# A change to a kernel

A Trainium2 kernel in raw Bass. Each change is traced through the code before it is run; then its result is given, and at the end why.

## The inputs

From the reference program:

~~~python
D_MODEL = 1024
BATCH = 1
SEQ = 512
DEPTH = 2
A_HEAD_DIM = 64
A_Q_HEADS = 8
A_KV_HEADS = 2
WINDOW = 128
ROPE_THETA = 10000.0
B_HEADS = 4
B_HEAD_DIM = 128
B_CONV = 4
B_CHUNK = 64
LRU_WIDTH = D_MODEL
LRU_BLOCKS = 4
LRU_CONV = 4
LRU_C = 8.0
D_FF = 4 * D_MODEL
A_Q_W = A_Q_HEADS * A_HEAD_DIM
A_KV_W = A_KV_HEADS * A_HEAD_DIM
B_W = B_HEADS * B_HEAD_DIM
HYB_SPLITS = (A_Q_W, A_KV_W, A_KV_W, 3 * B_W, B_W, B_HEADS, B_HEADS)
HYB_PROJ = A_Q_W + 2 * A_KV_W + 4 * B_W + 2 * B_HEADS
MIX_W = A_Q_W + B_W
N_HYB = (DEPTH + 1) // 2
N_REC = DEPTH // 2
DN_ALPHA = (2 * DEPTH) ** 0.25
DN_BETA = (8 * DEPTH) ** -0.25
LN_EPS = 1e-5
NORM_EPS = 1e-6
HEAD_DIM = 64
A_GROUPS = ((128, 1), (512, 4), (2048, 16))
A_HEADS_PER_GROUP = 4
A_HEADS = A_HEADS_PER_GROUP * len(A_GROUPS)
A_WIDTH = A_HEADS * HEAD_DIM
B_HEADS_2 = D_MODEL // HEAD_DIM
B_WIDTH = B_HEADS_2 * HEAD_DIM
N_A = DEPTH // 2
N_B = DEPTH - N_A
D_FF_2 = 2816
CONV_W = 3
ROPE_DIM = HEAD_DIM // 4
BLK = 128
def setup_inputs(seed=0):
    out = dict(first_inputs(seed))
    for name, value in second_inputs(seed + 1).items():
        if name != "x":
            out[name + "_2"] = value
    return out
def setup_inputs(seed=0):
    import zlib
    import numpy as np
    out = dict(_drawn_inputs(seed))
    spreads = {}
    factors = {'hyb_sinks': 26.336,
     'hyb_a_log': 3.104,
     'hyb_norm_w': 23.337,
     'rec_b_a': 51.386,
     'rec_b_x': 8.0,
     'conv_b_2': 4.932}
    for name, (base, spread) in spreads.items():
        noise = np.random.default_rng([zlib.crc32(name.encode()), seed]).standard_normal(out[name].shape)
        drawn = base * np.exp(spread * noise) if base else spread * noise
        out[name] = __import__('jax').numpy.asarray(drawn.astype(out[name].dtype))
    for name, factor in factors.items():
        out[name] = (out[name] * factor).astype(out[name].dtype)
    return out
~~~

## The kernel

This version passes the check below. Parts that the changes do not touch are left out, as marked.

~~~python
import numpy as np
import concourse.bass as bass
from concourse import mybir
from contextlib import ExitStack
from itertools import chain
F = mybir.dt.float32
R = mybir.dt.float32r
B16 = mybir.dt.bfloat16
ACT = mybir.ActivationFunctionType
ALU = mybir.AluOpType
AXX = mybir.AxisListType.X
T = 512
# ... lines 13 to 17 left out
    ("rcw", 32), ("rcb", 8), ("rba", 8), ("rbx", 8), ("lam", 8),
    ("bf", 1), ("fcw", 264), ("fcb", 88),
]
VEC_AT = {}
_n = 0
for _name, _k in VEC_SIZES:
    VEC_AT[_name] = _n
    _n += _k
# ... lines 26 to 32 stand in the diff
    for name, k in parts:
        out[name] = (at, k)
        at += k
    return out, at
QKV_ORDER = [0, 1, 12, 13, 2, 9, 14, 15, 10, 11, 16, 17, 3, 4, 5, 6, 7, 8]
HYB_ORDER = [1, 2, 3, 0] + list(range(4, 17)) + [21, 22] + list(range(17, 21))
KVF_ORDER = [0, 1, 2, 3, 4, 11, 12, 5, 6, 13, 14, 7, 8, 15, 16, 9, 10]
PARTS = (8, 8, 6)
# ... lines 41 to 72 left out
    def at(self, key, by=1):
        self.n += by
        self.value[key] = self.n
        return self.sem, by
    def at_all(self, keys):
        self.n += len(keys)
        for key in keys:
# ... lines 80 to 84 left out
    def wait_ge(self, signal, key):
        if self.e is COUNT:
            return
        value = signal.value[key]
        if self.met.get(signal, 0) < value:
            self.met[signal] = value
            self.e.wait_ge(signal.sem, value)
class Count:
    def then_inc(self, sem, by):
        return self
# ... lines 95 to 100 left out
def build_program(nc, D):
    with ExitStack() as ctx:
        def sb(name, shape, dt=F):
            return ctx.enter_context(nc.sbuf_tensor(name, shape, dt))
        signals = []
        def signal(name):
            signals.append(Signal(ctx.enter_context(nc.semaphore("s_" + name))))
# ... lines 108 to 128 left out
        ident, ones, onesd = cst["ident"], cst["ones"], cst["onesd"]
# ... lines 130 to 134 left out
        at0, n0 = places(C0)
        at2, n2 = places(C2)
        def vec(name, i=0, n=1, lo=0, hi=128):
            a = VEC_AT[name] + i
            return VEC[lo:hi, a:a + n]
        def c_of(base, at, name, lo=0, hi=128):
            a, k = at[name]
            return base[lo:hi, a:a + k]
        def c0(name, lo=0, hi=128):
            return c_of(Yf, at0, name, lo, hi)
        def c2(name, lo=0, hi=128):
            return c_of(ARf[:, 18 * T:], at2, name, lo, hi)
# ... lines 147 to 157 left out
        for u, (name, at, kb) in enumerate(PLAN):
# ... lines 159 to 184 left out
        def split_lo(dve, upto):
            for u in range(dve.units, min(upto, len(PLAN))):
                n, s = PLAN[u][2] * 128, u % NW
                dve.wait_ge(w_hi, u)
                if u == GATE_UNIT:
                    gate, cut = gate_cut(s)
                    dve.e.tensor_tensor(cut[:, :, 64:100], gate[:, :, 0:36], f32(cut[:, :, 0:36]), ALU.subtract).then_inc(*w_lo.at(u))
                    continue
                dve.e.tensor_tensor(WL[:, s, 0:n], RAW[:, s, 0:n], f32(WH[:, s, 0:n]), ALU.subtract).then_inc(*w_lo.at(u))
# ... lines 194 to 377 left out
        def rstd_act(act, out, var, scale, eps, own):
            act.e.activation(out, var, ACT.Ln, bias=eps, scale=scale).then_inc(*act_own.at(own))
# ... lines 380 to 393 left out
        def stats_end_dve(dve, n, v):
# ... lines 395 to 397 left out
            dve.e.tensor_tensor(S2[:, h], PS[b][:, h], S1[:, h], ALU.subtract).then_inc(*dve_own.at(("var", n, v)))
# ... lines 399 to 411 left out
        def center_dve(dve, n, i, v):
# ... lines 413 to 416 left out
            dve.e.tensor_tensor(TM[:, 3 + i % 3, h], X[:, i, h], PS[b][:, h], ALU.subtract).then_inc(*ln_c.at((n, i, v)))
        def layer_norm_dve(dve, n, v, between):
            stage, h = LN[n][3], HALF[v]
            for i in range(11):
# ... lines 421 to 423 left out
                if 0 <= m:
                    dve.wait_ge(x_hi, input_key(stage, m, v))
                    dve.wait_ge(x_norm, (n, m, v))
                    if n < 3:
                        dve.e.tensor_tensor(XL[:, m, h], X[:, m, h], f32(XH[:, m, h]), ALU.subtract).then_inc(*x_lo.at(input_key(stage, m, v)))
                    else:
                        dve.e.scalar_tensor_tensor(XL[:, m, h], X[:, m, h], vec("ng", m), f32(XH[:, m, h]),
                                                   ALU.mult, ALU.subtract).then_inc(*x_lo.at(input_key(stage, m, v)))
# ... lines 432 to 439 left out
        def layer_norm_act(act, n, v, between):
            name, l, _, stage = LN[n]
            h = HALF[v]
            for m in range(8):
# ... lines 444 to 446 left out
                if n < 3:
                    input_free(act, stage, v)
                    act.e.activation(XH[:, m, h], t, ACT.Identity, bias=b, scale=g).then_inc(*x_hi.at(input_key(stage, m, v)))
                act.e.activation(X[:, m, h], t, ACT.Identity, bias=b, scale=g).then_inc(*x_norm.at((n, m, v)))
                if n == 3:
                    input_free(act, stage, v)
                    act.wait_ge(x_norm, (n, m, v))
                    act.e.activation(XH[:, m, h], X[:, m, h], ACT.Copy, scale=vec("ng", m)).then_inc(*x_hi.at(input_key(stage, m, v)))
# ... lines 455 to 503 left out
        def rms_add_on_dve(dve, n, v, between):
            h = HALF[v]
            gi, gj, stage = ADD_ON[n]
            def low(i):
                m = i - 2
                if m >= 0:
                    dve.wait_ge(x_hi, input_key(stage, m, v))
                    dve.e.scalar_tensor_tensor(XL[:, m, h], X[:, m, h], vec("ng", gj + m), f32(XH[:, m, h]),
                                               ALU.mult, ALU.subtract).then_inc(*x_lo.at(input_key(stage, m, v)))
                between(i)
            rms_add_dve(dve, n, v, gi, low)
        def rms_add_on_act(act, n, v, between):
            _, gj, stage = ADD_ON[n]
            for m in range(8):
                act.wait_ge(*X_ADDED[n][v][m])
                input_free(act, stage, v)
                act.e.activation(XH[:, m, HALF[v]], X[:, m, HALF[v]], ACT.Copy, scale=vec("ng", gj + m)).then_inc(*x_hi.at(input_key(stage, m, v)))
# ... lines 521 to 620 left out
        def start_pool(pool):
# ... lines 622 to 624 left out
            pool.e.dma_start(CST[:, :], D["small"]).then_inc(*c_cst.at(0, 16))
            pool.e.dma_start(Yf[:, 0:n0], D["c0"]).then_inc(*c_c0.at(0, 16))
# ... lines 627 to 642 left out
        def start_dve(dve):
            dve.e.memset(EPS5, 1e-5)
            dve.e.memset(EPS6, 1e-6).then_inc(*eps_set.at(0))
            def x(m):
                dve.wait_ge(x_hi, ("hyb", m))
                dve.e.tensor_tensor(XL[:, m, :], X[:, m, :], f32(XH[:, m, :]), ALU.subtract).then_inc(*x_lo.at(("hyb", m)))
            def weights(u, i):
                h = HALVES[i]
                dve.wait_ge(w_hi if i else half_hi, u)
                dve.e.tensor_tensor(WL[:, u, h], RAW[:, u, h], f32(WH[:, u, h]), ALU.subtract).then_inc(*(w_lo if i else half_lo).at(u))
# ... lines 653 to 664 left out
        def conv_act(act, key, dst, ps, w, taps, first, u):
            act.wait_ge(unit_done, u)
            act.e.activation(dst, ps, ACT.Identity, bias=first, scale=w(taps - 1)).then_inc(*cv_act.at(key))
# ... lines 668 to 675 left out
        def softplus_act(act, own, out, x, tmp, ready):
# ... lines 677 to 681 left out
            act.e.activation(u, u, ACT.Exp, scale=-1.0).then_inc(*gate_act.at((own, "exp")))
# ... lines 683 to 719 left out
        def rope_act(act, key, u, b, dst, scale, view=lambda bank: bank):
            act.wait_ge(unit_done, u)
            act.e.activation(dst, view(PS[b][:, :]), ACT.Copy, scale=scale).then_inc(*rp_in.at(key))
        def rope_pool(pool, key, dst, cos, turned=rp_rot):
            pool.wait_ge(turned, key)
            pool.e.tensor_tensor(dst, dst, cos, ALU.mult).then_inc(*rp_cos.at(key))
# ... lines 726 to 728 left out
        def rope_dve(dve, key, dst, sin, tmp, turned=rp_rot):
            dve.wait_ge(turned, key)
            dve.e.tensor_tensor(tmp, tmp, sin, ALU.mult).then_inc(*rp_sin.at(key))
# ... lines 732 to 809 left out
        def mlp_dve(dve, l, take):
            w1, w2 = UNIT[f"w1_{l}"], UNIT[f"w2_{l}"]
            for what, q in MLP_PARTS:
                o = 16 * (q % 2)
                for m in range(8):
                    if what == "up":
# ... lines 816 to 820 left out
                        dve.e.tensor_tensor(H[:, o + 8 + m, :], h, f32(H[:, o + m, :]), ALU.subtract).then_inc(*h_lo.at((l, q, m)))
# ... lines 822 to 880 left out
        def ffn_act(act, l, n):
# ... lines 882 to 891 left out
            for what, q in FFN_PARTS:
                if what == "up":
                    for m in range(PARTS[q]):
                        for s in range(2):
# ... lines 896 to 903 left out
                            act.e.activation(pair[s], TM[:, 6 + s, :], ACT.Identity, bias=vec("fcb", 44 * l + blk),
                                             scale=vec("fcw", 132 * l + 3 * blk + 2)).then_inc(*f_a.at((l, q, m, s)))
# ... lines 906 to 921 left out
        def ffn_dve(dve, l, n, take):
# ... lines 923 to 932 left out
            def finish(q, m):
# ... lines 934 to 940 left out
                dve.e.tensor_tensor(H[:, o + 8 + m, :], g, f32(H[:, o + m, :]), ALU.subtract).then_inc(*h_lo.at((l, "f", q, m)))
# ... lines 942 to 1068 left out
        slide = Yf[:, 3328:3456].bitcast(B16)
# ... lines 1070 to 1077 left out
        def turn_sp(sp, r):
# ... lines 1079 to 1083 left out
            for q in range(4):
                mine, other = slice(32 * q, 32 * q + 32), slice(32 * (q ^ 1), 32 * (q ^ 1) + 32)
                sp.e.dma_start(hyb_tmp(r)[mine, :], QKA[r][other, :]).then_inc(*hyb_turn[r % 2].at(("hyb", r) if q == 3 else ("part", r, q), 16))
# ... lines 1087 to 1156 left out
        def hybrid_in_act(act):
# ... lines 1158 to 1171 left out
            for i in range(12):
# ... lines 1173 to 1177 left out
                if i == 3:
                    act.wait_ge(gate_dve, "beta row")
# ... lines 1180 to 1192 left out
            act.e.activation(PICK, c0("sel"), ACT.Copy).then_inc(*act_own.at("pick"))
            act.e.activation(slide, c0("slide"), ACT.Copy).then_inc(*act_own.at("slide"))
            def finish(m):
# ... lines 1196 to 1201 left out
                act.e.activation(rs, rs, ACT.Exp, scale=-0.5).then_inc(*nm_rs.at(m))
# ... lines 1203 to 1241 left out
        def hybrid_in_dve(dve):
# ... lines 1243 to 1256 left out
            for i in range(12):
                split_for(split_lo, dve, us, i + 1, 2)
                if i == 3:
                    dve.wait_ge(ev_act, us[3])
                    dve.e.tensor_tensor(BR[0:4, :], PS[6][0:4, :], GATES[0:4, :], ALU.add).then_inc(*gate_dve.at("beta row"))
                    dve.e.scalar_tensor_tensor(GROW[0], PS[6][32:36, :], vec("dtb", 0, 1, 32, 36), GATES[32:36, :],
                                               ALU.add, ALU.add).then_inc(*gate_dve.at("decay row"))
# ... lines 1264 to 1270 left out
            def pieces(key, out, at, row, rest, piece, ready):
# ... lines 1272 to 1274 left out
                dve.e.tensor_copy(out[p0:p0 + 4, :], row).then_inc(*dve_own.at((key, "piece 0")))
                yield
                dve.wait_ge(dve_own, (key, "piece 0"))
                dve.e.tensor_tensor(rest, row, out[p0:p0 + 4, :], ALU.subtract).then_inc(*dve_own.at((key, "rest 0")))
# ... lines 1279 to 1284 left out
                dve.e.tensor_tensor(rest, rest, piece, ALU.subtract).then_inc(*dve_own.at((key, "rest 1")))
# ... lines 1286 to 1340 left out
        def window_pe(pe):
            def scores(s):
                j, n = WIN[s]
                k0, nk = win_keys(s)
                pe.wait_ge(act_own, "slide")
                pe.wait_ge(rp_out, ("hyb", 1 + j))
                for hp in range(2):
# ... lines 1348 to 1351 left out
                    pe.e.matmul(PS[4 + hp][:, 0:nk], identb, slide[:, 256 - nk:256], start=True, stop=False)
                for hp in range(2):
                    lo = 64 * hp
                    pe.e.matmul(PS[4 + hp][:, 0:nk], QA[j][lo:lo + 64, 128 * n:128 * n + 128], KA[lo:lo + 64, 128 * k0:128 * n + 128],
                                start=False, stop=True).then_inc(*at_s.at((s, hp)))
            def turn(s):
# ... lines 1358 to 1361 left out
                for hp in range(2):
                    pe.wait_ge(at_n, (s, hp))
                    for x in range(win_keys(s)[1] // 128):
                        at = 256 * hp + 128 * x
                        mm = pe.e.transpose(PS[6][:, at:at + 128], win_p(s, hp)[:, 128 * x:128 * x + 128], ident)
                mm.then_inc(*at_t.at(s))
            def out(s):
# ... lines 1369 to 1377 left out
                for x in range(nk // 128):
                    for hp in range(2):
                        lo = 64 * hp
                        mm = pe.e.matmul(PS[7][lo:lo + 64, 128 * n:128 * n + 128], VA[:, 128 * (k0 + x) + lo:128 * (k0 + x) + lo + 64],
# ... lines 1382 to 1391 left out
        def window_dve(dve):
            for i in range(len(WIN) + 3):
                if i == 2:
                    rope_dve(dve, ("hyb", 4), QKA[4], c0("sin"), hyb_tmp(4), hyb_turn[0])
# ... lines 1396 to 1413 left out
                if 0 <= i - 3 and WIN[i - 3][1] == 3:
                    j = WIN[i - 3][0]
                    dve.wait_ge(x_hi, ("hwo", j))
                    dve.e.tensor_tensor(XL[:, j, :], QA[j], f32(XH[:, j, :]), ALU.subtract).then_inc(*x_lo.at(("hwo", j)))
                yield
        def window_act(act):
            for i in range(len(WIN) + 3):
                if 0 <= i - 1 < len(WIN):
                    s = i - 1
                    act.wait_ge(at_r, (s, "1/l"))
                    for hp in range(2):
                        act.e.activation(win_p(s, hp), win_p(s, hp), ACT.Copy, scale=win_cols(s, 4)[:, hp:hp + 1]).then_inc(*at_n.at((s, hp)))
# ... lines 1426 to 1454 left out
        bgcol = COL[:, 64:80].rearrange("p (c h) -> p c h", c=4)
        spare = [sl(24 + i) for i in range(8)] + [TM[:, 5, :], TM[:, 6, :], TM[:, 7, :], Y[:, 7, :]]
        def by4(t):
            return t.rearrange("p (c i) -> p c i", c=4)
        def each(m):
            return m[:, None, :].broadcast_to([128, 4, 128])
        def along(v, h):
            return v[:, :, h:h + 1].broadcast_to([128, 4, 128])
# ... lines 1463 to 1474 stand in the diff
        KB = [sl(22), sl(23), TM[:, 2, :], TM[:, 3, :]]
        def delta_gates_pe(pe, h):
            for key, b, rows in (("g", 4, GP), ("b", 5, BP)):
                claim(pe, b)
                pe.wait_ge(act_own, "pick")
                pe.wait_ge(hyb_pieces, key)
                pe.e.matmul(PS[b][:, :], PICK[:, 128 * h:128 * h + 128], rows, start=True, stop=True).then_inc(*d_pe[h].at(key))
            pe.until[4], pe.until[5] = [(d_act[h], "gl")], [(d_dve[h], "kb")]
        def delta_gates_act(act, h):
            _, _, _, _, _, _, d_, _, f_ = delta_tiles(h)
            gl, kt = COL[:, 80 + 4 * h:84 + 4 * h], COL[:, 100 + 4 * h:104 + 4 * h]
            act.wait_ge(d_dve[h], "d0")
            act.e.activation(f_, PS[4][:, :], ACT.Exp).then_inc(*d_act[h].at("eg"))
# ... lines 1488 to 1491 left out
        def delta_gates_dve(dve, h):
# ... lines 1493 to 1496 left out
            dve.e.tensor_tensor(kt, PS[4][:, 127:T:128], gcol[:, :, h], ALU.subtract)
            dve.e.tensor_tensor(by4(d_), by4(PS[4][:, :]), along(gcol, h), ALU.subtract).then_inc(*d_dve[h].at("d0"))
# ... lines 1499 to 1502 left out
        def delta_gates_pool(pool, h):
            _, _, _, _, _, _, d_, e_, _ = delta_tiles(h)
            pool.wait_ge(d_act[h], "dc")
            pool.e.tensor_tensor(by4(d_), by4(d_), each(c0("mi")), ALU.mult).then_inc(*d_pool[h].at("m1"))
            pool.wait_ge(d_pool[h], "m1")
            pool.e.tensor_tensor(by4(e_), by4(d_), each(c0("ms")), ALU.mult).then_inc(*d_pool[h].at("m2"))
        def delta_pe(pe, h):
            P, Q, K, V, a_, c_, d_, e_, f_ = delta_tiles(h)
            did, dve, act, pool = d_pe[h], d_dve[h], d_act[h], d_pool[h]
            def four(key, a, b):
                for gs in CH:
                    mm = pe.e.matmul(P[:, gs], a[:, gs], b[:, gs], start=True, stop=True)
                mm.then_inc(*did.at(key))
            def turn(key, a):
# ... lines 1517 to 1531 stand in the diff
            pe.wait_ge(dve, "kb")
            pe.wait_ge(dve, "qk")
            four("kk", K, KB[h])
            yield
            pe.wait_ge(dve, "at")
            turn("tk", K)
            yield
# ... lines 1539 to 1563 stand in the diff
            pe.wait_ge(pool, "ka")
            pe.wait_ge(act, "fd")
            pe.wait_ge(dve, ("T", 6))
            four("w", a_, f_)
            yield
            for c, gs in enumerate(CH):
                so, sn, vn = delta_state(a_, c)
                pe.wait_ge(dve, ("oc", c - 1) if c else "nw")
                mm = pe.e.matmul(P[:, 0:128], f_[:, gs], V[:, gs], start=True, stop=c == 0)
                if c:
                    pe.wait_ge(dve, ("S", c - 1))
                    mm = pe.e.matmul(P[:, 0:128], c_[:, gs], so, start=False, stop=True)
# ... lines 1576 to 1578 left out
                if c:
                    pe.e.matmul(P[:, 256:384], so, Q[:, gs], start=True, stop=False)
                mm = pe.e.matmul(P[:, 256:384], vn, d_[:, gs], start=c == 0, stop=True)
                if c < 3:
                    pe.wait_ge(pool, "kl")
                    mm = pe.e.matmul(P[:, 128:256], e_[:, gs], vn, start=True, stop=True)
# ... lines 1585 to 1587 left out
            pe.wait_ge(act, "sq")
            pe.e.matmul(P, ones, a_, start=True, stop=True).then_inc(*did.at("n"))
            pe.until[h] = [(act, "ln")]
            yield
        def delta_act(act, h):
            P, Q, K, V, a_, c_, d_, e_, f_ = delta_tiles(h)
            pe, did, dve, pool = d_pe[h], d_act[h], d_dve[h], d_pool[h]
            yield
# ... lines 1596 to 1611 stand in the diff
            yield
            act.wait_ge(pe, "n")
            act.e.activation(c_, P, ACT.Ln, bias=EPS6, scale=1.0 / 128).then_inc(*did.at("ln"))
            act.wait_ge(did, "ln")
            act.e.activation(c_, c_, ACT.Exp, scale=-0.5).then_inc(*did.at("rs"))
        def delta_dve(dve, h):
            P, Q, K, V, a_, c_, d_, e_, f_ = delta_tiles(h)
            pe, act, did, pool = d_pe[h], d_act[h], d_dve[h], d_pool[h]
            gl = COL[:, 80 + 4 * h:84 + 4 * h]
            dve.wait_ge(pe, "kq")
            dve.wait_ge(pool, "m2")
            dve.e.tensor_tensor(d_, P, d_, ALU.mult).then_inc(*did.at("qk"))
            yield
            dve.wait_ge(pe, "kk")
            dve.e.tensor_tensor(c_, P, e_, ALU.mult).then_inc(*did.at("at"))
            yield
# ... lines 1628 to 1666 stand in the diff
            yield
            for c, gs in enumerate(CH):
                so, sn, vn = delta_state(a_, c)
                dve.wait_ge(pe, ("u", c))
                dve.e.tensor_copy(vn, P[:, 0:128]).then_inc(*did.at(("v", c)))
                yield
                dve.wait_ge(pe, ("o", c))
                if c == 0:
                    dve.e.tensor_copy(sn, P[:, 128:256]).then_inc(*did.at(("S", c)))
                elif c < 3:
                    dve.wait_ge(act, "gl")
                    dve.wait_ge(did, ("S", c - 1))
                    dve.e.scalar_tensor_tensor(sn, so, gl[:, c:c + 1], P[:, 128:256], ALU.mult, ALU.add).then_inc(*did.at(("S", c)))
                dve.e.tensor_copy(Q[:, gs], P[:, 256:384]).then_inc(*did.at(("oc", c)))
# ... lines 1681 to 1685 left out
            dve.e.scalar_tensor_tensor(e_, e_, vec("hnw"), c_, ALU.mult, ALU.mult).then_inc(*did.at("y"))
            dve.wait_ge(did, "y")
            dve.e.tensor_copy(XH[:, 4 + h, :], e_).then_inc(*did.at("hi"))
            dve.wait_ge(did, "hi")
            dve.e.tensor_tensor(XL[:, 4 + h, :], e_, f32(XH[:, 4 + h, :]), ALU.subtract).then_inc(*x_lo.at(("hwo", 4 + h)))
        def delta_pool(pool, h):
            P, Q, K, V, a_, c_, d_, e_, f_ = delta_tiles(h)
            pe, act, dve, did = d_pe[h], d_act[h], d_dve[h], d_pool[h]
            pool.wait_ge(act, "eg")
            pool.wait_ge(pe, "kq")
            pool.e.tensor_tensor(Q, Q, f_, ALU.mult).then_inc(*did.at("qg"))
# ... lines 1697 to 1703 stand in the diff
            for _ in range(11):
                yield
            pool.wait_ge(pe, ("s", 6))
            pool.wait_ge(act, "kc")
            pool.e.tensor_tensor(by4(a_), by4(K), along(bgcol, h), ALU.mult).then_inc(*did.at("ka"))
            pool.wait_ge(act, "kt")
            pool.wait_ge(act, "fd")
            kt = COL[:, 100 + 4 * h:104 + 4 * h]
            pool.e.tensor_tensor(by4(e_), by4(K), kt[:, :, None].broadcast_to([128, 4, 128]), ALU.mult).then_inc(*did.at("kl"))
# ... lines 1713 to 1717 left out
            pool.e.tensor_tensor(e_, Q, Z[h], ALU.mult).then_inc(*did.at("gated"))
# ... lines 1719 to 1747 left out
        def hybrid_mix_pool(pool):
# ... lines 1749 to 1753 left out
            rope_pool(pool, ("hyb", 4), QKA[4], c0("cos"), hyb_turn[0])
# ... lines 1755 to 1762 left out
        def recurrent_pe(pe):
# ... lines 1764 to 1770 left out
            for half in range(2):
                for which in range(2):
                    u = rwg[2 * half + which]
                    pe.wait_ge(w_lo, u)
                    for mo in range(4):
                        m, b = 4 * half + mo, i % 4
                        claim(pe, b)
                        for k in range(2):
                            kk = 2 * (m // 2) + k
                            pe.wait_ge(g_x, kk)
                            mm = three(pe, PS[b][:, :], u, 2 * mo + k, H[:, 16 + kk, :], H[:, 24 + kk, :], k == 0, k == 1)
                        if mo == 3:
# ... lines 1783 to 1790 left out
        def recurrent_act(act):
# ... lines 1792 to 1800 left out
            for half in range(2):
                for which in range(2):
                    u = rwg[2 * half + which]
                    if i:
                        split_hi(act, u + AHEAD)
                    for mo in range(4):
                        m, b = 4 * half + mo, i % 4
# ... lines 1808 to 1810 left out
                        if mo == 3:
# ... lines 1812 to 1820 left out
            def decay(m):
# ... lines 1822 to 1824 left out
                act.e.activation(RB[m], RA[m], ACT.Tanh, scale=P8[:, m:m + 1]).then_inc(*r_t.at(m))
                act.e.activation(RA[m], RA[m], ACT.Exp, scale=NL[:, m:m + 1]).then_inc(*r_a.at(m))
# ... lines 1827 to 1869 left out
        def x_split_dve(dve, m):
            dve.wait_ge(x_hi, ("gate", m))
            dve.e.tensor_tensor(H[:, 24 + m, :], XR[m], f32(H[:, 16 + m, :]), ALU.subtract).then_inc(*g_x.at(m))
        def recurrent_dve(dve):
# ... lines 1874 to 1904 left out
            def low(m):
                dve.wait_ge(x_hi, ("rwo", m))
                dve.e.tensor_tensor(REC_LO[m], XR[m], f32(REC_HI[m]), ALU.subtract).then_inc(*x_lo.at(("rwo", m)))
# ... lines 1908 to 1945 left out
        LG, LEAST, SUM = [sl(i)[0:4, :] for i in (22, 23, 10)], DK[0][0:4, :], DK[1][0:4, :]
# ... lines 1947 to 1996 left out
        def dil_scores_pe(pe, d):
            jb, ns = DIL[d]
            blocks, width = dil_blocks(d)
# ... lines 2000 to 2015 left out
            for i, (n, cols, q, k, k0) in enumerate(blocks):
                for hp in range(2):
                    lo = 64 * hp
# ... lines 2019 to 2147 left out
        def dil_exp_act(act, d):
            blocks, _ = dil_blocks(d)
# ... lines 2150 to 2165 left out
        def dilated_in_act(act):
            us0 = UNIT["qkv"]
            for i, (us, banks, what, jb) in enumerate(QKV_UNITS):
# ... lines 2169 to 2174 left out
                elif what == "v":
# ... lines 2176 to 2184 left out
                    if jb == 3:
# ... lines 2186 to 2193 left out
                        for g in range(3):
                            act.e.activation(WG[g], (c2("cos", 0, 36), c2("sin", 0, 36), DK[5][0:36, :])[g], ACT.Copy, scale=0.0).then_inc(*dl_g.at(("zero", g)))
# ... lines 2196 to 2212 left out
        def dil_max_dve(dve, d):
            jb, ns = DIL[d]
            blocks, width = dil_blocks(d)
# ... lines 2216 to 2223 left out
        def dilated_in_dve(dve):
            us0, sin = UNIT["qkv"], c2("sin")
# ... lines 2226 to 2230 left out
            def rope_sin(i):
# ... lines 2232 to 2234 left out
                dve.e.tensor_tensor(beside4(tmp, jb), beside4(tmp, jb), apart(sin, jb), ALU.mult).then_inc(*rp_sin.at(key))
# ... lines 2236 to 2244 left out
            def first_three():
# ... lines 2246 to 2248 left out
                dve.e.tensor_tensor(sin, sin, RQ, ALU.mult).then_inc(*dve_own.at("sin / rms"))
                dve.wait_ge(dve_own, "sin / rms")
# ... lines 2251 to 2253 left out
                dve.wait_ge(pool_own, "cos / rms")
                dve.e.tensor_tensor(rotated(what, jb), rotated(what, jb), c2("cos"), ALU.mult).then_inc(*rp_cosd.at(("dil", what, jb)))
# ... lines 2256 to 2294 left out
        def dil_shift_dve(dve):
# ... lines 2296 to 2304 left out
            for g in range(3):
                dve.e.tensor_tensor(LG[g].rearrange("p (i r) -> p i r", r=4), least, by_token(PS[4 + g], g),
                                    ALU.subtract).then_inc(*dl_r.at(("shift", g)))
        def dil_sums_dve(dve):
            total = SUM.rearrange("p (i r) -> p i r", r=4)
            part = LEAST.rearrange("p (i r) -> p i r", r=4)
# ... lines 2311 to 2320 left out
        def dil_weights_act(act):
# ... lines 2322 to 2324 left out
            act.e.activation(LEAST, LEAST, ACT.Exp, scale=-1.0).then_inc(*act_own.at("1/sum"))
            for g in range(3):
                act.wait_ge(dl_r, ("weight", g))
                act.wait_ge(dl_g, ("zero", g))
# ... lines 2329 to 2337 left out
        def dil_rest_dve(dve):
            for g in range(3):
                dve.wait_ge(dl_g, ("high", g))
                dve.e.tensor_tensor(WG[g][32:36, :], LG[g], f32(WG[g][0:4, :]), ALU.subtract).then_inc(*dl_low.at(g))
# ... lines 2342 to 2344 left out
        def dilated_in_pool(pool):
            pool.wait_ge(c_c2, 0)
            pool.wait_ge(st_r, ("ln", "x"))
            pool.e.tensor_tensor(c2("cos"), c2("cos"), RQ, ALU.mult).then_inc(*pool_own.at("cos / rms"))
            pool.wait_ge(pool_own, "cos / rms")
# ... lines 2350 to 2352 left out
        def dilated_mix_pe(pe):
            pe.until[4], pe.until[5], pe.until[6] = [[(dl_r, ("sum", g))] for g in range(3)]
            ahead = beside(pe, UNIT["woa"][:3], OUT_BANKS["woa"], XHS[:6], XLS[:6], ready_of("woa", 6))
            for jb in range(6):
# ... lines 2357 to 2364 left out
                for d in [d for d in range(8) if DIL[d][0] == jb]:
                    for n, cols, q, k, k0 in dil_blocks(d)[0]:
                        nb = (cols.stop - cols.start) // 128
                        for x in range(nb):
                            for hp in range(2):
                                lo = 64 * hp
# ... lines 2371 to 2399 left out
        def dilated_mix_dve(dve):
            for jb in range(6):
# ... lines 2402 to 2405 left out
                dve.e.tensor_tensor(XL[:, jb, :], DQ[jb], f32(XH[:, jb, :]), ALU.subtract).then_inc(*x_lo.at(("woa", jb)))
# ... lines 2407 to 2438 left out
        def fox_scores_pe(pe, s):
            jb, n = FOX[s]
            nk = 128 * (n + 1)
            for hp in range(2):
                lo = 64 * hp
# ... lines 2444 to 2455 left out
            for hp in range(2):
                lo = 64 * hp
# ... lines 2458 to 2470 left out
        def fox_out_pe(pe, jb, ns):
# ... lines 2472 to 2477 left out
            for n in ns:
                s = 4 * jb + n
                for x in range(n + 1):
                    for hp in range(2):
                        lo = 64 * hp
# ... lines 2483 to 2624 left out
        def fox_rest_dve(dve, jb):
            dve.wait_ge(x_hi, ("wob", jb))
            dve.e.tensor_tensor(OUT_LO[jb], FQ[jb], f32(OUT_HI[jb]), ALU.subtract).then_inc(*x_lo.at(("wob", jb)))
        def gate_pieces_dve(dve):
# ... lines 2629 to 2633 left out
            for i in range(3):
                dve.e.tensor_copy(PIECE[:, i, :], CR).then_inc(*gate_dve.at(("piece", i)))
                dve.wait_ge(gate_dve, ("piece", i))
                if i < 2:
                    dve.e.tensor_tensor(CR, CR, PIECE[:, i, :], ALU.subtract).then_inc(*gate_dve.at(("rest", i)))
                    dve.wait_ge(gate_dve, ("rest", i))
        def fox_in_dve(dve):
# ... lines 2641 to 2649 left out
            for m in range(8):
# ... lines 2651 to 2654 left out
                dve.e.tensor_tensor(XL[:, m, :], GAINED[m], f32(XH[:, m, :]), ALU.subtract).then_inc(*x_lo.at(("kvf", m)))
# ... lines 2656 to 2877 left out
        block = ctx.enter_context(nc.Block())
        @block.sync
        def _(eng):
            sync_engine(lane(eng))
        @block.tensor
        def _(eng):
            tensor_engine(lane(eng))
        @block.scalar
        def _(eng):
            scalar_engine(lane(eng))
        @block.vector
        def _(eng):
            vector_engine(lane(eng))
        @block.gpsimd
        def _(eng):
            gpsimd_engine(lane(eng))
def shape_constants():
    f = np.float32
    idx = np.arange(128)
    small = np.zeros((4, 128, 128), f)
    small[0] = np.eye(128)
    small[1] = 1.0 / 1024
    small[2] = 1.0
    NEG = -1e30
    small[3] = np.where(idx[None, :] <= idx[:, None], 0, NEG)
    small = small.transpose(1, 0, 2).reshape(128, -1)
    def tables(half, theta):
        inv = (f(theta) ** (-np.arange(half, dtype=f) / f(half))).astype(f)
        ang = (np.arange(T, dtype=f)[:, None] * inv[None, :]).astype(f)
        cos, sin = np.ones((64, T), f), np.zeros((64, T), f)
        for k in range(2 * half):
            cos[k] = np.cos(ang[:, k % half])
            sin[k] = np.sin(ang[:, k % half]) * (-1 if k < half else 1)
        return np.tile(cos, (2, 1)), np.tile(sin, (2, 1))
    q, k = idx[:, None], idx[None, :]
    k2 = np.arange(256)[None, :]
    dist = q + 128 - k2
    slide = np.where((dist >= 0) & (dist < 128), 0, NEG).astype(f)
    dil1 = np.where((dist >= 0) & (dist <= 128), 0, NEG).astype(f)
    dil3 = np.where((k <= q) & ((q - k) % 4 == 0), 0, NEG).astype(f)
# ... lines 2918 to 2929 stand in the diff
    sel2 = np.zeros((128, 2, 128), f)
    for h in range(4):
        sel[h, h, :] = 1
        sel[32 + h, h, :] = 1
        sel[64 + h, h, :] = 1
        for lo in (0, 32):
            sel2[lo + h, h // 2, 64 * (h % 2):64 * (h % 2) + 64] = 1
    cos, sin = tables(32, 10000.0)
    c0 = dict(cos=cos, sin=sin, mi=mi, ms=ms, lv=lv, idc=idc, sel=sel.reshape(128, -1), slide=slide)
    cos, sin = tables(8, 500000.0)
    c2 = dict(cos=cos, sin=sin, dil1=dil1, dil3=dil3, sel2=sel2.reshape(128, -1))
    return small, *(np.ascontiguousarray(np.concatenate([c[n] for n, _ in parts], 1), dtype=f)
                    for c, parts in ((c0, C0), (c2, C2)))
def kernel(**inputs):
# ... lines 2944 to 2947 left out
    I = {k: _np.asarray(v) for k, v in inputs.items()}
    f = _np.float32
    def units(w, kb=8):
        K, N = w.shape
# ... lines 2952 to 2961 left out
    small = _np.zeros((1024, 128), w.dtype)
    small[:, 0:4] = be
    small[:, 32:36] = al
    order = [h for j in range(4) for h in (j, 4 + j)]
    qa = qa.reshape(1024, 8, 64)[:, order].reshape(1024, 512)
    A["hyb"] = units(_np.concatenate([small, qkv, z, qa, ka, va], axis=1))
# ... lines 2968 to 2979 left out
    for w in (I["rec_w_a"][0], I["rec_w_x"][0]):
        a = w.reshape(4, 2, 128, 2, 128).transpose(0, 3, 2, 1, 4).reshape(2, 4, 128, 256)
        g.append(a.transpose(0, 2, 1, 3).reshape(2, 128, 1024))
# ... lines 2983 to 2995 left out
    def at(v, lo):
        out = _np.zeros((128, 1), f)
        out[lo:lo + v.shape[0], 0] = v
        return out
    V = dict(
# ... lines 3001 to 3009 left out
    A["small"], A["c0"], A["c2"] = shape_constants()
# ... lines 3011 to 3019 left out
~~~

## The check

Each version is built for the chip and then run in the instruction-level simulator with its race detector on. The run must end, and the outputs must be finite and agree with the reference within bounds. A version can fail by a data race, a semaphore race, a deadlock, NaN or inf, wrong values, a read of memory that it has not written, or a refusal by the build. The simulator fills memory that was never written with NaN and refuses most reads of bytes that still belong to an earlier tile.

## Change 1, to the kernel above

~~~diff
--- before.py
+++ after.py
@@ -26,7 +26,7 @@
 NVEC = _n
 SMALL = ["ident", "onesd", "ones", "causal"]
 SWAP8 = [i ^ 8 if i < 16 else i for i in range(32)]
-C0 = [("cos", 512), ("sin", 512), ("mi", 128), ("ms", 128), ("lv", 384), ("idc", 64), ("sel", 512), ("slide", 256)]
+C0 = [("cos", 512), ("sin", 512), ("mi", 128), ("ms", 128), ("lv", 160), ("idc", 32), ("sel", 512), ("slide", 256)]
 C2 = [("cos", 512), ("sin", 512), ("dil1", 256), ("dil3", 128), ("sel2", 256)]
 def places(parts):
     at, out = 0, {}
@@ -1463,12 +1463,13 @@
         def delta_tiles(h):
             d_, e_, f_ = spare[3 * h:3 * h + 3]
             return PS[h][:, :], QKV[h], QKV[4 + h], QKV[8 + h], XF[:, 4 + h, :], XF[:, 12 + h, :], d_, e_, f_
-        def blocks(t, half=0):
-            return t[:, 256 * half:256 * half + 256]
-        def by64(t):
-            return t.rearrange("p (c i) -> p c i", c=4)
+        QUARTERS = (0, 32, 64, 96)
+        def small(t, part=0):
+            return t[:, 128 * part:128 * part + 128]
         def level(l):
-            return c0("lv")[:, 64 * l:64 * l + 64][:, None, :].broadcast_to([128, 4, 64])
+            return c0("lv")[:, 32 * l:32 * l + 32][:, None, :].broadcast_to([128, 4, 32])
+        def pairs(t):
+            return by4(t[:, 256:512])
         def delta_state(a_, c):
             return (a_[:, 128 * (c % 2):128 * (c % 2) + 128], a_[:, 128 * ((c + 1) % 2):128 * ((c + 1) % 2) + 128],
                     a_[:, 256 + 128 * (c % 2):384 + 128 * (c % 2)])
@@ -1517,15 +1518,15 @@
                 for gs in CH:
                     mm = pe.e.transpose(P[:, gs], a[:, gs], ident)
                 mm.then_inc(*did.at(key))
-            def halves(key, a, b):
+            def quarters(key, a, b):
                 for c in range(4):
-                    for lo in (0, 64):
-                        mm = pe.e.matmul(P[lo:lo + 64, 64 * c:64 * c + 64], a(c, lo), b(c, lo), start=True, stop=True)
+                    for lo in QUARTERS:
+                        mm = pe.e.matmul(P[lo:lo + 32, 32 * c:32 * c + 32], a(c, lo), b(c, lo), start=True, stop=True)
                 mm.then_inc(*did.at(key))
-            def block(t, half=0):
-                return lambda c, lo: t[lo:lo + 64, 256 * half + 64 * c:256 * half + 64 * c + 64]
+            def block(t, part=0):
+                return lambda c, lo: t[lo:lo + 32, 128 * part + 32 * c:128 * part + 32 * c + 32]
             def decays(c, lo):
-                return c_[lo:lo + 64, 128 * c + lo:128 * c + lo + 64]
+                return c_[lo:lo + 32, 128 * c + lo:128 * c + lo + 32]
             claim(pe, h)
             four("kq", K, Q)
             yield
@@ -1539,25 +1540,42 @@
             pe.wait_ge(act, "kc")
             turn("tv", V)
             yield
-            for lv in range(1, 6):
+            pe.wait_ge(dve, "vb")
+            quarters(("y", 0), decays, lambda c, lo: ident[lo:lo + 32, lo:lo + 32])
+            yield
+            for lv in range(1, 5):
                 pe.wait_ge(dve, ("T", lv - 1))
-                halves(("y", lv), decays, block(e_))
+                quarters(("y", lv), decays, block(e_))
                 yield
                 pe.wait_ge(dve, ("y", lv))
-                halves(("t", lv), block(e_, 1), block(a_))
-                yield
-                if lv == 5:
-                    pe.wait_ge(dve, ("Tt", lv))
-                    halves(("s", lv), block(a_), block(e_, 1))
-                    yield
+                quarters(("t", lv), block(e_, 1), block(a_))
+                yield
+            pe.wait_ge(dve, ("T", 4))
+            for c in range(4):
+                for lo in (0, 64):
+                    mm = pe.e.matmul(P[lo + 32:lo + 64, 32 * c:32 * c + 32], c_[lo:lo + 32, 128 * c + lo + 32:128 * c + lo + 64],
+                                     block(e_)(c, lo), start=True, stop=True)
+            mm.then_inc(*did.at(("y", 5)))
+            yield
+            pe.wait_ge(dve, ("y", 5))
+            for c in range(4):
+                for lo in (0, 64):
+                    pe.e.matmul(P[lo:lo + 32, 128 + 32 * c:160 + 32 * c], block(a_)(c, lo + 32), block(e_, 1)(c, lo + 32), start=True, stop=True)
+                mm = pe.e.matmul(P[32:64, 128 + 32 * c:160 + 32 * c], block(e_, 1)(c, 32), block(a_)(c, 32), start=True, stop=True)
+            mm.then_inc(*did.at(("s", 5)))
+            yield
+            pe.wait_ge(act, "f2")
             pe.wait_ge(dve, ("T", 5))
             for c in range(4):
-                mm = pe.e.matmul(P[64:128, 64 * c:64 * c + 64], c_[0:64, 128 * c + 64:128 * c + 128], block(e_)(c, 0), start=True, stop=True)
+                mm = pe.e.matmul(P[64:128, 256 + 64 * c:320 + 64 * c], c_[0:64, 128 * c + 64:128 * c + 128], pairs(e_)[0:64, c, :],
+                                 start=True, stop=True)
             mm.then_inc(*did.at(("y", 6)))
             yield
+            pe.wait_ge(act, "fd")
             pe.wait_ge(dve, ("y", 6))
             for c in range(4):
-                mm = pe.e.matmul(P[0:64, 64 * c:64 * c + 64], block(a_)(c, 64), block(e_, 1)(c, 64), start=True, stop=True)
+                mm = pe.e.matmul(P[0:64, 64 * c:64 * c + 64], a_[64:128, 64 * c:64 * c + 64], f_[64:128, 128 * c + 64:128 * c + 128],
+                                 start=True, stop=True)
             mm.then_inc(*did.at(("s", 6)))
             yield
             pe.wait_ge(pool, "qg")
@@ -1596,16 +1614,17 @@
             yield
             act.wait_ge(pe, "tk")
             act.e.activation(K, P, ACT.Copy).then_inc(*did.at("kc"))
-            yield
-            yield
             for _ in range(11):
                 yield
-            act.wait_ge(dve, ("T", 5))
+            act.wait_ge(dve, ("T", 4))
             act.wait_ge(pool, "zero")
-            for lo in (0, 64):
-                fd = act.e.activation(by4(f_[lo:lo + 64, :])[:, :, lo:lo + 64], by64(blocks(e_, 1)[lo:lo + 64, :]), ACT.Copy)
-            fd.then_inc(*did.at("fd"))
-            for _ in range(2 + 1 + 8):
+            for lo in QUARTERS:
+                act.e.activation(by4(f_[lo:lo + 32, :])[:, :, lo:lo + 32], by4(small(e_, 1)[lo:lo + 32, :]), ACT.Copy)
+            yield
+            act.wait_ge(pe, ("s", 5))
+            act.e.activation(by4(f_[64:96, :])[:, :, 96:128], by4(P[64:96, 128:256]), ACT.Copy, scale=-1.0).then_inc(*did.at("f2"))
+            act.e.activation(by4(f_[0:32, :])[:, :, 32:64], by4(P[0:32, 128:256]), ACT.Copy, scale=-1.0).then_inc(*did.at("fd"))
+            for _ in range(1 + 2 + 1 + 8):
                 yield
             act.wait_ge(dve, ("oc", 3))
             act.e.activation(a_, Q, ACT.Square).then_inc(*did.at("sq"))
@@ -1628,39 +1647,40 @@
             yield
             dve.wait_ge(pe, "tv")
             dve.e.tensor_tensor(by4(V), by4(P), along(bcol, h), ALU.mult).then_inc(*did.at("vb"))
-            dve.wait_ge(did, "at")
-            for lo in (0, 64):
-                mo = dve.e.tensor_tensor(by64(blocks(a_, 1)[lo:lo + 64, :]), by4(c_[lo:lo + 64, :])[:, :, lo:lo + 64],
-                                         level(0)[lo:lo + 64], ALU.mult)
-            mo.then_inc(*did.at("pairs"))
-            dve.wait_ge(did, "pairs")
-            dve.e.tensor_tensor(by64(blocks(e_, 1)), c0("idc")[:, None, :].broadcast_to([128, 4, 64]), by64(blocks(a_, 1)),
-                                ALU.subtract).then_inc(*did.at("T0"))
-            dve.wait_ge(did, "T0")
-            dve.e.transpose(blocks(e_), blocks(e_, 1)).then_inc(*did.at(("T", 0)))
-            yield
-            for lv in range(1, 6):
+            yield
+            dve.wait_ge(pe, ("y", 0))
+            dve.e.tensor_tensor(by4(small(a_)), by4(small(P)), level(0), ALU.mult).then_inc(*did.at(("y", 0)))
+            dve.wait_ge(did, ("y", 0))
+            dve.e.tensor_tensor(by4(small(e_)), c0("idc")[:, None, :].broadcast_to([128, 4, 32]), by4(small(a_)),
+                                ALU.subtract).then_inc(*did.at(("Tt", 0)))
+            dve.wait_ge(did, ("Tt", 0))
+            dve.e.transpose(small(e_, 1), small(e_)).then_inc(*did.at(("T", 0)))
+            yield
+            for lv in range(1, 5):
                 dve.wait_ge(pe, ("y", lv))
-                dve.e.tensor_tensor(by64(blocks(a_)), by64(P[:, 0:256]), level(lv), ALU.mult).then_inc(*did.at(("y", lv)))
+                dve.e.tensor_tensor(by4(small(a_)), by4(small(P)), level(lv), ALU.mult).then_inc(*did.at(("y", lv)))
                 yield
                 dve.wait_ge(pe, ("t", lv))
                 dve.wait_ge(did, ("T", lv - 1))
-                dve.e.tensor_tensor(blocks(e_), blocks(e_), P[:, 0:256], ALU.subtract).then_inc(*did.at(("Tt", lv)))
-                if lv < 5:
-                    dve.wait_ge(did, ("Tt", lv))
-                    dve.e.transpose(blocks(e_, 1), blocks(e_)).then_inc(*did.at(("T", lv)))
-                    yield
-                    continue
-                yield
-                dve.wait_ge(pe, ("s", lv))
-                dve.e.tensor_tensor(blocks(e_, 1), blocks(e_, 1), P[:, 0:256], ALU.subtract).then_inc(*did.at(("T", lv)))
-                yield
+                dve.e.tensor_tensor(small(e_), small(e_), small(P), ALU.subtract).then_inc(*did.at(("Tt", lv)))
+                dve.wait_ge(did, ("Tt", lv))
+                dve.e.transpose(small(e_, 1), small(e_)).then_inc(*did.at(("T", lv)))
+                yield
+            dve.wait_ge(pool, "zero")
+            for lo in (0, 32):
+                dve.e.tensor_copy(pairs(e_)[lo:lo + 32, :, lo:lo + 32], by4(small(e_))[lo:lo + 32])
+            dve.wait_ge(pe, ("y", 5))
+            dve.e.tensor_copy(small(a_), small(P)).then_inc(*did.at(("y", 5)))
+            yield
+            dve.wait_ge(pe, ("s", 5))
+            dve.e.tensor_scalar(pairs(e_)[32:64, :, 0:32], by4(small(P, 1))[32:64], -1.0, None, ALU.mult).then_inc(*did.at(("T", 5)))
+            yield
             dve.wait_ge(pe, ("y", 6))
-            dve.e.tensor_copy(a_[64:128, 0:256], P[64:128, 0:256]).then_inc(*did.at(("y", 6)))
+            dve.e.tensor_copy(a_[64:128, 0:256], P[64:128, 256:512]).then_inc(*did.at(("y", 6)))
             yield
             dve.wait_ge(pe, ("s", 6))
-            dve.wait_ge(pool, "zero")
-            dve.e.tensor_scalar(by4(f_[0:64, :])[:, :, 64:128], by64(P[0:64, 0:256]), -1.0, None, ALU.mult).then_inc(*did.at(("T", 6)))
+            dve.wait_ge(act, "fd")
+            dve.e.tensor_scalar(by4(f_[0:64, :])[:, :, 64:128], by4(P[0:64, 0:256]), -1.0, None, ALU.mult).then_inc(*did.at(("T", 6)))
             yield
             dve.wait_ge(pe, "w")
             dve.e.tensor_scalar(c_, P, -1.0, None, ALU.mult).then_inc(*did.at("nw"))
@@ -1697,7 +1717,9 @@
             yield
             yield
             pool.wait_ge(did, "qg")
-            pool.e.memset(f_, 0.0).then_inc(*did.at("zero"))
+            pool.e.memset(f_, 0.0)
+            pool.wait_ge(dve, "at")
+            pool.e.memset(e_[0:32, 256:512], 0.0).then_inc(*did.at("zero"))
             yield
             yield
             yield
@@ -2918,12 +2940,11 @@
     j, i = q, k
     mi = (i >= j).astype(f)
     ms = (i > j).astype(f)
-    row, col = idx[:, None] % 64, np.arange(64)[None, :]
+    row, col = idx[:, None] % 32, np.arange(32)[None, :]
     lv = []
-    for l in range(6):
-        j, i = (row, col) if l == 0 else (col, row)
+    for l in range(5):
         b = 1 << l
-        lv.append(((i // (2 * b) == j // (2 * b)) & (i // b % 2 == 1) & (j // b % 2 == 0)).astype(f))
+        lv.append(((row // (2 * b) == col // (2 * b)) & (row // b % 2 == 1) & (col // b % 2 == 0)).astype(f))
     lv = np.concatenate(lv, 1)
     idc = (row == col).astype(f)
     sel = np.zeros((128, 4, 128), f)
~~~

### Trace

1. The hunks, in order.
- `C0`: `lv` goes from 384 to 160 columns and `idc` from 64 to 32; `sel` and `slide` move down inside `Yf`.
- Helpers: `QUARTERS`, `small` (128 columns), `level` (32 wide), `pairs` (columns 256:512 as 4×64).
- `quarters`, `block`, `decays`: 32×32 matmuls into `P` = `PS[h]` at partitions 0, 32, 64, 96.
- `delta_pe`: new `("y",0)`, levels 1 to 4, new `("y",5)` and `("s",5)`, `("y",6)` into `P[64:128, 256:512]`, `("s",6)` reads `f_`.
- `delta_act`: four copies into `f_`, new key `"f2"`, `"fd"` moved, yields changed.
- `delta_dve`: new level chain in `small(e_)`, `small(e_,1)`, `small(a_)`; `pairs(e_)` is built.
- `delta_pool`: extra memset of `e_[0:32, 256:512]` behind `wait_ge(dve, "at")`.
- `shape_constants`: five 32-wide masks, 32-wide `idc`.

2. Constants. The total is 512+512+128+128+160+32+512+256 = 2240, down from 2496. `lv` is 5×32 = 160 and `level(4)` reads 128:160. The bf16 `slide` at `Yf[:, 3328:3456]` lies above both totals. No overlap arises.

3. Yields. The driver of these generators is left out. PE from `"tv"` to `("y",6)`: formerly 1+10+1 = 12, now 1+1+8+1+1 = 12. DVE from `"vb"` to `("y",6)`: formerly 1+8+3 = 12, now 1+1+8+1+1 = 12. ACT after `"kc"`: formerly 2+11+11 = 24, now 11+1+12 = 24. PE issues `("s",5)` after 4+1+8+1 = 14 yields; ACT waits on it after 2+11+1 = 14, taking one yield in the unprinted line before the ACT hunk. The counts agree.

4. `("y",0)` on PE. It writes `P[lo:lo+32, 0:128]` after `wait_ge(dve, "vb")`, the key of the last DVE read of `P`. That key comes after `"at"` on the same semaphore, so `c_` is written. `ident[lo:lo+32, lo:lo+32]` starts on the same partition as `decays(c, lo)` and the output. The Trainium skill, "TensorE: Matmul & The Clock Gate", allows tile positions 0, 32, 64 and 96, so the operands are legal.

5. Do the `quarters` matmuls collide in bank h? For c = 0 they run row tile 0 into partitions 0:32, row tile 32 into 32:64, and so on. The next write into partitions 0:32 (c = 1) comes again from row tile 0. Each quadrant sees one row tile only. The Trainium skill, "PSUM — Partial Sum Buffer", names the hazard as two TensorE writes from different row tiles of one tiling mode into one bank and quadrant. That does not occur here.

6. Levels 1 to 4. PE `("y",lv)` waits on `("T",lv-1)`, which follows the last DVE read of `P`. DVE writes `small(a_)` after PE `("y",lv)`, whose semaphore value covers PE `("t",lv-1)`, the earlier reader of `a_`. The transpose into `small(e_,1)` follows `wait_ge(pe, ("t",lv))` and `("Tt",lv)`. Both parts of `e_` are written at level 0 before level 1 reads them. All ordered.

7. `("y",5)`. With lo = 0 row tile 0 writes `P[32:64, 0:128]`; with lo = 64 row tile 64 writes `P[96:128, 0:128]`. One row tile per quadrant again. DVE then copies all of `small(P)`; partitions 0:32 and 64:96 hold the `("t",4)` result, written and finite, and later only `block(a_)(c,32)` and `block(a_)(c,96)` are read.

8. `("s",5)` on PE, c = 0. First, row tile 32 writes `P[0:32, 128:160]`. Second, row tile 96 writes `P[64:96, 128:160]`. Third, row tile 32 writes `P[32:64, 128:160]`. For c = 3 the columns are 224:256 on the same partitions. No quadrant takes two row tiles. The group waits on `dve ("y",5)`, which is the read of `P`.

9. Readers after `("s",5)`. ACT runs `wait_ge(pe, ("s",5))`, then reads `P[64:96, 128:256]` for `"f2"` and `P[0:32, 128:256]` for `"fd"`. DVE runs the same wait and reads `by4(small(P,1))[32:64]`. No wait lies between ACT and DVE, and both read bank h. Their quadrants are 2 and 0 against 1. The collision unit of step 5 is bank and quadrant, so these reads do not collide.

10. `("y",6)` on PE. It waits on `act "f2"` and `dve ("T",5)`, not on `"fd"`. It writes `P[64:128, 256:512]`, quadrants 2 and 3, while ACT may still be reading `P[0:32, 128:256]`, quadrant 0. Different quadrants and different bytes. The ACT read of quadrant 2 is closed by `pe.wait_ge(act, "f2")`. DVE's `("y",6)` read of `P[64:128, 256:512]` may also overlap the `"fd"` read, again in other quadrants. `("s",6)` writes `P[0:64, 0:256]` behind `pe.wait_ge(act, "fd")`.

11. Who writes `pairs(e_)[0:64, c, :]`, columns 256+64c to 320+64c? Pool zeroes `e_[0:32, 256:512]` after `"at"`, the last read of the mask in `e_`. DVE copies into `[0:32, :, 0:32]` after `wait_ge(pool, "zero")` and into `[32:64, :, 32:64]`. `("T",5)` fills `[32:64, :, 0:32]`. The block `[0:32, :, 32:64]` stays zero. The two copies carry no increment; later DVE instructions `("y",5)` and `("T",5)` do, and PE waits on the latter. Their source `small(e_)` was written at `("Tt",4)`, which DVE waited on. The tile is complete.

12. `f_`. `memset(f_, 0.0)` lost its increment; `"zero"` now sits on the next Pool memset. The Trainium skill, "GPSIMD Engine Reference", gives strict per-core partitions, completion only when all eight cores are done, and a warning only for reading another core's partitions. Each core finishes its share of the first memset before the second. The four ACT copies follow `("T",4)` and `"zero"`, and write the diagonal blocks; `"f2"` and `"fd"` come later on ACT's FIFO and write disjoint off-diagonal blocks. `("s",6)` reads `f_[64:128, ...]` after `"fd"`. Pool's `"kl"` write over `e_` waits on `"fd"` and `("s",6)`, covering both ACT's and PE's reads.

13. Values. `c_` block is Aᵀ, strictly upper. `("y",0)` gives A, and the lower mask of level 0 fits, so `small(e_)` = T and `small(e_,1)` = Tᵀ. Each level computes T − T·mask(A·T). `("y",5)` gives Y = A21·T11. `P[0:32]` gets Yᵀ·T22ᵀ, negated into the upper block of `f_`; `P[32:64]` gets T22·Y, negated into the lower block of `pairs(e_)`. `("y",6)` is A21·T over 64 rows, and `("s",6)` multiplies by the 64-wide Tᵀ in `f_[64:128]`. `f_` ends as the full Tᵀ as before.

14. Weighing. No unwritten read, count mismatch, wait cycle or algebra fault was found. The riskiest new access is the `("y",6)` write into bank h beside ACT's `"fd"` read; it is closed by the quadrant split together with `pe.wait_ge(act, "f2")`. The remaining risk is the writes without their own increment. The forecast is a pass.

Verdict before the run: it passes the check (chance of passing: 66 in 100).

### Result

The version passed the check. It also gave the right result on a Trainium2 chip.

## Why change 1 passed

A near version failed with a data race:

~~~text
PsumBankConflict: PSUM bank conflict (core 0): PE WRITE(ps0) and the earlier Activation READ(ps0) both use PSUM bank 0, partitions 64-95, and nothing orders them: the earlier instruction is Activation instruction #233 and engine PE is only synchronized with Activation instructions through #223.
Prior Instruction I-15191 : ACT Activation out=[dt.float32@AR_set+1061984:[[16384, 32], [128, 4], [1, 32]]] in=[dt.float32@ps0_set+32896:[[512, 32], [1, 128]], 0, -1, 0] func=ActivationFunctionType.Copy  update:S[s_d_act0]++1
[cut]
~~~

From that version to this one:

~~~diff
--- before.py
+++ after.py
@@ -1565,4 +1565,5 @@
             mm.then_inc(*did.at(("s", 5)))
             yield
+            pe.wait_ge(act, "f2")
             pe.wait_ge(dve, ("T", 5))
             for c in range(4):
@@ -1622,7 +1623,6 @@
             yield
             act.wait_ge(pe, ("s", 5))
-            for lo in (0, 64):
-                fd = act.e.activation(by4(f_[lo:lo + 32, :])[:, :, lo + 32:lo + 64], by4(P[lo:lo + 32, 128:256]), ACT.Copy, scale=-1.0)
-            fd.then_inc(*did.at("fd"))
+            act.e.activation(by4(f_[64:96, :])[:, :, 96:128], by4(P[64:96, 128:256]), ACT.Copy, scale=-1.0).then_inc(*did.at("f2"))
+            act.e.activation(by4(f_[0:32, :])[:, :, 32:64], by4(P[0:32, 128:256]), ACT.Copy, scale=-1.0).then_inc(*did.at("fd"))
             for _ in range(1 + 2 + 1 + 8):
                 yield
~~~

The most exposed place is bank `PS[h]` after `("s", 5)`. ACT reads `P[64:96, 128:256]` and `P[0:32, 128:256]`, while PE goes on to write `P[64:128, 256 + 64 * c:320 + 64 * c]` for `("y", 6)`. The columns are disjoint, which gives no protection. Two engines collide per bank and 32-partition quadrant whatever the columns, and the message applies that rule.

In the near version PE waited only on `dve ("T", 5)`, so nothing ordered its write after ACT's read. The message names that read: Activation I-15191, a Copy from `ps0_set+32896` = 64 × 512 + 128, which is `P[64:96, 128:256]`, bank 0, partitions 64-95. The PE instruction is cut; in the printed code the `("y", 6)` matmuls are the only PE writes to this bank between `("s", 5)` and `pe.wait_ge(act, "fd")`.

The passing version puts `"f2"` on that read and adds `pe.wait_ge(act, "f2")` ahead of those matmuls. The read that carries `"fd"` stays unordered against `("y", 6)`, but it lies in partitions 0-31, and the `("s", 6)` write there follows `pe.wait_ge(act, "fd")`. Such a collision on the chip raises an error, and the colliding read mostly returns wrong data; the near version on a chip: not run.

The trace in hindsight. Step 10 decided it: the ACT read of partitions 64-95 is closed by `pe.wait_ge(act, "f2")`, and the `"fd"` read lies in another quadrant. Step 12 is false in "gives strict per-core partitions": in a Pool compute instruction the cores are counted from the operand's start partition; both memsets start at partition 0, so the finding stands. Step 3 rested on the left-out generator driver. It is false in "the unprinted line before the ACT hunk": that `yield` is printed in `delta_act`, and the count of 14 stands. The simulator run found no race at the writes without their own increment, the doubt left in step 14, and the chip run gave the right result.

To carry over. When a change makes one engine read a PSUM tile while PE's next matmul writes other columns of the same bank, list the 32-partition quadrants of both. Every shared quadrant needs PE to be ordered after that read, for example by a PE wait on an increment carried by that read or by a later compute instruction of the reading engine.
